# A change to a kernel

A Trainium2 kernel in raw Bass. Each change is traced through the code before it is run; then its result is given, and at the end why.

## The inputs

From the reference program:

~~~python
D_MODEL = 1024
BATCH = 1
SEQ = 256
DEPTH = 1
PLE_DIM = 256
SGU_CHUNK = 128
SGU_GROUPS = 8
SGU_WIDTH = D_MODEL
SGU_GROUP_DIM = SGU_WIDTH // SGU_GROUPS
ATT_HEADS = 16
HEAD_DIM = 64
ATT_WIDTH = ATT_HEADS * HEAD_DIM
MOBA_BLOCK = 256
MOBA_TOPK = 3
Q_CHUNK = 64
REL_BUCKETS = 32
REL_MAX_DIST = 1024
D_FF = 4 * D_MODEL
EPS = 1e-6
SPLITS = (SGU_WIDTH, SGU_WIDTH, ATT_WIDTH, ATT_WIDTH, ATT_WIDTH, D_MODEL, D_MODEL)
IN_COLS = sum(SPLITS)
_gather_blocks = jax.vmap(jax.vmap(lambda blocks, idx: blocks[idx]))
SSD_HEAD_DIM = 64
D_SSD = D_MODEL
SSD_HEADS = D_SSD // SSD_HEAD_DIM
SSD_GROUPS = 2
SSD_STATE = 128
CONV_K = 4
SSD_CHUNK = 128
CONV_CH = D_SSD + 2 * SSD_GROUPS * SSD_STATE
ATTN_HEAD_DIM = 64
D_ATTN = D_MODEL
ATTN_Q_HEADS = D_ATTN // ATTN_HEAD_DIM
ATTN_KV_HEADS = 2
Q_PER_KV = ATTN_Q_HEADS // ATTN_KV_HEADS
D_KV = ATTN_KV_HEADS * ATTN_HEAD_DIM
WINDOW = 128
ATTN_SCALE = ATTN_HEAD_DIM ** -0.5
D_MIX = D_SSD + D_ATTN
MOE_GROUPS = 8
TOP_K = 2
def setup_inputs(seed=0):
    out = dict(first_inputs(seed))
    for name, value in second_inputs(seed + 1).items():
        if name != "x":
            out[name + "_2"] = value
    return out
def setup_inputs(seed=0):
    import zlib
    import numpy as np
    out = dict(_drawn_inputs(seed))
    spreads = {}
    factors = {'ln_v_g': 3.988,
     'ln_v_b': 6.666,
     'norm_ple_g': 5.083,
     'conv_b_2': 2.727,
     'd_skip_2': 6.491,
     'ssd_norm_2': 3.778,
     'attn_sinks_2': 5.111,
     'attn_norm_2': 2.793,
     'norm_ffn_2': 4.178,
     'norm_final_2': 2.818}
    for name, (base, spread) in spreads.items():
        noise = np.random.default_rng([zlib.crc32(name.encode()), seed]).standard_normal(out[name].shape)
        drawn = base * np.exp(spread * noise) if base else spread * noise
        out[name] = __import__('jax').numpy.asarray(drawn.astype(out[name].dtype))
    for name, factor in factors.items():
        out[name] = (out[name] * factor).astype(out[name].dtype)
    return out
~~~

## The kernel

This version passes the check below. Parts that the changes do not touch are left out, as marked.

~~~python
from contextlib import ExitStack
import math
import numpy as np
import concourse.bass as bass
from concourse import mybir
F32 = mybir.dt.float32
F32R = mybir.dt.float32r
I32 = mybir.dt.int32
ALU = mybir.AluOpType
ACT = mybir.ActivationFunctionType
AX_X = mybir.AxisListType.X
P = 128
D = 1024
S = 256
MT = S // P
# ... lines 16 to 23 left out
CT = 12
TAPS = 4
NE, EG = 64, 8
FE = 512
# ... lines 28 to 33 stand in the diff
HALF = 2048
Q_SCALE = DH ** -0.5
PANELS = ([("v", 0), ("v", 1), ("u", 0), ("u", 1), ("q", 0), ("q", 1), ("k", 0), ("k", 1),
           ("va", 0), ("va", 1), ("gb", 0), ("gb", 1), ("ga", 0), ("ga", 1), ("wo", 0), ("wo", 1)]
# ... lines 38 to 59 left out
def program(nc, x_in, p_in, norm_mix_g, w_in, w_sgu, b_sgu, ln_v_g, ln_v_b, rel_bias, w_out, norm_ffn_g,
# ... lines 61 to 81 left out
    with ExitStack() as ctx:
        def sb(name, shape, dt=F32):
            return ctx.enter_context(nc.sbuf_tensor(name, shape, dt))
        def sem(name):
            return ctx.enter_context(nc.semaphore(name))
# ... lines 87 to 96 left out
        h_hi, heT, pick_r, pick_g, put, gates_seen, hT = in_turn(
# ... lines 98 to 101 left out
        hid_hi, hid_lo, t_hi, t_lo, xeT, _, h_e, y_lo, y_hi, areas = in_turn(
# ... lines 103 to 110 left out
        ident = sb("ident", [P, P])
# ... lines 112 to 118 left out
        stats = sb("stats", [P, 16])
# ... lines 120 to 130 left out
        def area(n, k=1):
            return areas[:, n:n + k, :].rearrange("p a n -> p (a n)")
# ... lines 133 to 136 left out
        xn = rows_area(9)
# ... lines 138 to 151 left out
        q2T, xraw, xc, sz = (cols_area(0), area(1, 2)[:, 0:CT * (S + TAPS - 1)].rearrange("p (c t) -> p c t", c=CT),
                             area(3, 2)[:, 0:CT * S].rearrange("p (c t) -> p c t", c=CT), rows_area(5))
        scale_row = area(6)[:, 0:S]
        xtok, xdt, y, att = rows_area(6), rows_area(7), rows_area(8), rows_area(9)
        k2T = area(4)[:, 1024:1536].rearrange("p (g t) -> p g t", g=2)
        v2 = area(4)[:, 1536:1792].rearrange("p (m c) -> p m c", m=MT)
        b_tok = area(4)[:, 1792:2048].rearrange("p (g n) -> p g n", g=2)
        dt_cols = area(3)[0:HEADS, 0:S]
        decay = area(1).rearrange("p (h l) -> p h l", h=HEADS)
        state = area(2)[:, 0:1024]
        xde = area(2)[:, 1024:2048]
# ... lines 163 to 169 stand in the diff
        gate_of_slot = stats[:, 0:1]
        logits = area(3)[:, 0:144].rearrange("p (m e) -> p m e", m=MT)
        one_hot = area(3)[:, 1100:1100 + 768].rearrange("p (n m e) -> p n m e", n=6, m=MT)
        marks, above_b, ones_b = (area(3)[:, 1100 + 128 * n:1100 + 128 * n + 64].bitcast(mybir.dt.bfloat16) for n in range(3))
        marks = marks.rearrange("p (m e) -> p m e", m=MT)
        def routing(at, *dims):
            n = MT * math.prod(dims)
            letters = "abc"[:len(dims)]
            spec = f"p (m {' '.join(letters)}) -> p m {' '.join(letters)}"
            return area(3)[:, at:at + n].rearrange(spec, m=MT, **dict(zip(letters, dims)))
# ... lines 180 to 184 left out
        banks = [ctx.enter_context(nc.psum_tensor(f"bank{b}", [P, 512], F32)) for b in range(8)]
# ... lines 186 to 190 left out
        gains_loaded, out_stored = sem("gains_loaded"), sem("out_stored")
# ... lines 192 to 196 left out
        rows_turned, cols_ready, ws_turned, wsT_ready = (sem("rows_turned"), sem("cols_ready"), sem("ws_turned"),
                                                         sem("wsT_ready"))
        line_ready, line_copied, p_turned, pT_ready = sem("line_ready"), sem("line_copied"), sem("p_turned"), sem("pT_ready")
        squares, mean_ready, root_ready, rstd_ready = sem("squares"), sem("mean_ready"), sem("root_ready"), sem("rstd_ready")
# ... lines 201 to 208 stand in the diff
        merged, x_ready, hid_squared, hid_rounded, hid_ready = (sem("merged"), sem("x_ready"), sem("hid_squared"),
                                                                sem("hid_rounded"), sem("hid_ready"))
        pT_rounded = sem("pT_rounded")
        proj_done, sink_ready = sem("proj_done"), sem("sink_ready")
# ... lines 213 to 223 left out
        pair_landed = {(w, e): sem(f"{w}{e}_landed") for w in ("gate", "odd_gate", "up", "down")
                       for e in range(2)}
        picked, gathered, xe_a, xe_d = sem("picked"), sem("gathered"), sem("xe_by_scalar"), sem("xe_by_vector")
        gated, upped, silu_ready, he_ready = sem("gated"), sem("upped"), sem("silu_ready"), sem("he_ready")
        he_turned, heT_ready, put_turned, put_ready = sem("he_turned"), sem("heT_ready"), sem("put_turned"), sem("put_ready")
# ... lines 229 to 236 stand in the diff
            count = [0]
            def link(ins):
                count[0] += 1
                ins.then_inc(step, 1)
                eng.wait_ge(step, count[0])
# ... lines 242 to 259 left out
        def expert_panel(w, e, odd):
            s = {"up": 0, "down": 2, "gate": 4}[w] + e
            place = area(6 + 2 * e, 2) if w == "gate" and not odd else slots[:, s, :]
            return place.rearrange("p (k n) -> p k n", k=4 if w == "down" else 8)
# ... lines 264 to 266 left out
        X_MLP, X_PLE, X_OUT1, X_MIX2, X_MOE = 4, 8, 10, 14, 18
# ... lines 268 to 276 left out
        def _(sp):
            sp.dma_start(x[:, :, :], x_in[0].rearrange("(m p) c -> p m c", p=P)).then_inc(x_loaded, 16)
            def load_rows():
# ... lines 280 to 282 left out
                sp.dma_start(final_rows, norm_final_g.rearrange("(c p) -> c p", p=P)).then_inc(rows_loaded, 16)
                for name, (first, n) in ROWS.items():
# ... lines 285 to 293 left out
                    sp.dma_start(small_rows[first:first + n], src).then_inc(rows_loaded, 16)
            for q in range(2 * NP):
                p, (kind, j) = q // 2, PANELS[q // 2]
                k = shape(p)[0] // 2
                if q >= RAW:
                    sp.wait_ge(w_ready, q - RAW + 1)
# ... lines 300 to 303 left out
                if q == 1:
                    sp.dma_start(table[0:BUCKETS, :], rel_bias).then_inc(table_loaded, 16)
                    sp.dma_start(area(6)[0:BUCKETS + 1, 0:LINE], bucket_of_line).then_inc(bucket_loaded, 16)
                    sp.dma_start(w_s, w_sgu[0].rearrange("g t s -> t g s")).then_inc(ws_loaded, 16)
                if q == 3:
                    sp.dma_start(ln_vecs[:, 0, :], ln_v_g.to_broadcast([P, D])).then_inc(ln_loaded, 16)
                    sp.dma_start(ln_vecs[:, 1, :], ln_v_b.to_broadcast([P, D])).then_inc(ln_loaded, 16)
                if q == 11:
                    for n, v in enumerate((dt_bias, a_log, d_skip, attn_sinks)):
                        sp.dma_start(heads4[:, n, :], v.to_broadcast([P, HEADS])).then_inc(heads_loaded, 16)
                    sp.dma_start(dtw[:, :, :], columns(w_in_2, 2560, HEADS)).then_inc(dtw_loaded, 16)
            def load(w, i, pair, odd, beyond):
                weights, used = {"gate": (w_gate, gated), "up": (w_up, upped), "down": (w_down, downed)}[w]
                tokens = [None if beyond is None else tokens_of(pair, e) for e in range(2)]
                if not isinstance(i, int) or (w == "gate" and i > 1) or (w != "gate" and i > 0):
                    sp.wait_ge(used, i - 1 if w == "gate" else i)
                for e in range(2):
                    if isinstance(i, int) and (w, i) == ("gate", 0):
                        sp.wait_ge(turned, 4 * T_SSD + 4)
                    elif isinstance(i, int) and (w, i, e) == ("up", 0, 0):
                        sp.wait_ge(w_ready, 2 * NP)
                    elif isinstance(i, int) and (w, i, e) in (("up", 0, 1), ("down", 0, 0)):
                        sp.wait_ge(panel_done, NP - 1)
                    elif isinstance(i, int) and (w, i) in (("down", 0), ("gate", 1)):
                        sp.wait_ge(panel_done, NP)
                    cond = {} if beyond is None else {"cond": tokens[e] > beyond}
                    sp.dma_start(expert_panel(w, e, odd), weights[0, 2 * pair + e].rearrange("(p k) n -> p k n", p=P),
                                 **cond).then_inc(pair_landed["odd_gate" if w == "gate" and odd else w, e], 16)
# ... lines 332 to 343 stand in the diff
            sp.wait_ge(marks_done, 1)
            fullest = sp.value_load(count_i[0:1, NE:NE + 1], min_val=0, max_val=S)
            rest_of_pass(0, 0)
            with sp.If(fullest > SLOTS):
                with sp.Fori(1, PASSES) as r:
                    for w in ("gate", "up", "down"):
# ... lines 350 to 359 stand in the diff
            for made in (ident[:, :], window[:, :]):
                nc.gpsimd.memset(made, 0.0)
            for made in (upper[:, :], above[:, :], one[:, :], ones[:, :]):
                link(nc.gpsimd.memset(made, 1.0))
            nc.gpsimd.affine_select(out=ident[:, :], in_=ident[:, :], compare_op=ALU.not_equal, fill=1.0, base=0,
# ... lines 365 to 384 left out
            pool.dma_start(final_g, norm_final_g.rearrange("(a n) -> a n", a=1).to_broadcast([P, D])).then_inc(final_loaded, 16)
            pool.dma_start(p_rows, p_in[0, 0].rearrange("(m p) c -> p m c", p=P)).then_inc(p_loaded, 16)
            for half in range(2):
                at = slice(512 * half, 512 * half + 512)
                pool.wait_ge(x_ready, X_MLP + 2 * half + 2)
                if half == 0:
                    pool.wait_ge(final_loaded, 16)
# ... lines 392 to 395 left out
            for m in range(MT):
                nc.gpsimd.tensor_scalar(x[:, m, :], xg[:, m, :], stats[:, 8 + m:9 + m], 1.0, ALU.mult, ALU.mult).then_inc(x_ready, 1)
            nc.gpsimd.memset(xraw[:, :, 0:TAPS - 1], 0.0).then_inc(pads_zero, 1)
            pool.wait_ge(row_ready, 1)
            for j in range(3):
                pool.wait_ge(emptied_a, emptied("a", AT["xbc", j]))
                part = xraw[:, 4 * j:4 * j + 2, TAPS - 1:]
                nc.gpsimd.tensor_tensor(part, part, scale_row.unsqueeze(1).to_broadcast([P, 2, S]), ALU.mult).then_inc(xbc_scaled, 1)
            pool.wait_ge(y_gated, 1)
            pool.dma_start(gains[:, 0, :], norm_ffn_2.to_broadcast([P, D])).then_inc(gains_loaded, 16)
# ... lines 406 to 412 stand in the diff
            for half in range(2):
                pool.wait_ge(x_ready, X_OUT1 + 2 * half + 2)
                for m in range(MT):
                    to, row, gain = (v.rearrange(order, k=KT)[:, :, 64 * half:64 * half + 64]
                                     for v, order in ((t_all[:, m, :], "t (k p) -> t k p"), (x[:, m, :], "t (p k) -> t k p"),
                                                      (gains[:, 0, :], "t (p k) -> t k p")))
# ... lines 419 to 423 left out
        def _(act):
            link = linker(act, act_step)
            act_ = nc.scalar.activation
            def sum_squares(src, n, squared, first=0):
                for i in range(D // n):
                    part = slice(n * i, n * i + n)
                    last = act_(squared[:, 0, part], src[:, 0, part], ACT.Square,
                                accum_out=stats[:, first + i:first + i + 1])
                last.then_inc(squares, 1)
# ... lines 433 to 435 left out
            def norm(t, n_stats):
                norms[0] += 1
                act.wait_ge(mean_ready, norms[0])
                act_(stats[:, 4:4 + n_stats], stats[:, 4:4 + n_stats], ACT.Sqrt).then_inc(root_ready, 1)
# ... lines 440 to 518 left out
            act_(xn[:, 1, :], x[:, 1, :], ACT.Copy, scale=stats[:, 9:10]).then_inc(xn_a, 1)
# ... lines 520 to 528 left out
            act_(stats[:, 14:16], stats[:, 14:16], ACT.Sqrt).then_inc(v_root, 1)
# ... lines 530 to 584 left out
            act.wait_ge(x_ready, X_PLE)
# ... lines 586 to 590 left out
            act_(stats[:, 4:8], stats[:, 4:8], ACT.Sqrt).then_inc(root_ready, 2)
# ... lines 592 to 613 left out
            for j in range(3):
                act.wait_ge(conv_ready, 4 * j + 4)
                part = xc[:, 4 * j:4 * j + 4, :].rearrange("p c t -> p (c t)")
                act_(part, part, ACT.Silu).then_inc(xc_ready, 1)
# ... lines 618 to 630 left out
            for n in range(8):
                act.wait_ge(seg_ready, n + 1)
                part = decay[:, 4 * (n % 4):4 * (n % 4) + 4, :].rearrange("p h l -> p (h l)")
                act_(part, part, ACT.Exp).then_inc(decay_exp, 1)
# ... lines 635 to 645 left out
            for half in range(2):
                turn(T_FFN2, (2 * half + 1,))
                for m in range(MT):
                    part = slice(512 * half, 512 * half + 512)
                    last = act_(rows_area(2)[:, m, part], x[:, m, part], ACT.Square,
                                accum_out=stats[:, 2 * half + m:2 * half + m + 1])
            last.then_inc(squares, 1)
            norm(T_FFN2, MT)
            act.wait_ge(rstd_ready, norms[0])
            for m in range(MT):
                act.wait_ge(t_made, 3 + m)
                link(act_(t_all[:, m, :], t_all[:, m, :], ACT.Copy, scale=stats[:, 8 + m:9 + m]))
                act_(t_hi[:, m, :], t_all[:, m, :], ACT.Copy).then_inc(t_rounded, 1)
            act.wait_ge(route_max, 1)
            act_(step_exp, steps, ACT.Exp)
            act_(group_exp, from_top, ACT.Exp).then_inc(route_exp, 1)
            def gather(couple, half, bank=0):
                act.wait_ge(gathered, 4 * couple + 2 * half + 1)
# ... lines 664 to 669 stand in the diff
                    gather(couple + 1, 0)
                act.wait_ge(he_turned, i + 1)
                act_(heT[:, :, :].rearrange("p c s -> p (c s)"), banks[2][:, :], ACT.Copy).then_inc(heT_ready, 1)
                act.wait_ge(put_turned, i + 1)
                if not first:
                    act.wait_ge(ye_d, i)
                act_(gates_seen[:, :], banks[3][:, 0:S], ACT.Copy, accum_out=gate_of_slot).then_inc(gate_kept, 1)
# ... lines 677 to 684 stand in the diff
            experts(0, 0, first=True)
            experts(0, 1)
            act.wait_ge(marks_done, 1)
            fullest = act.value_load(count_i[0:1, NE:NE + 1], min_val=0, max_val=S)
            with act.Fori(1, PAIRS // 2 - 1) as j:
                experts(j, 0)
                experts(j, 1)
            experts(PAIRS // 2 - 1, 0)
            experts(PAIRS // 2 - 1, 1, last=True)
            with act.If(fullest > SLOTS):
                with act.Fori(1, PASSES) as r:
                    gather(r * (PAIRS // 2), 0)
                    gather(r * (PAIRS // 2), 1, 2)
                    with act.Fori(0, PAIRS // 2 - 1) as j:
                        experts(r * (PAIRS // 2) + j, 0)
# ... lines 700 to 708 stand in the diff
            mm, turn_tile = nc.tensor.matmul, nc.tensor.transpose
            def banks_empty(p):
                for engine, s in (("a", emptied_a), ("d", emptied_d)):
                    if emptied(engine, p):
                        pe.wait_ge(s, emptied(engine, p))
            def turn(t, places=range(4)):
                src, _ = TURNS[t]
                for b in places:
                    for k in (2 * b, 2 * b + 1):
                        for m in range(MT):
                            at = S * (k % 2) + P * m
                            last = turn_tile(turn_bank(t, b)[:, at:at + P], src[:, m, P * k:P * k + P], ident[:, :])
# ... lines 721 to 723 left out
            def product(psum, a, a_at, b, b_at, start, stop, shared=False):
                for n, (i, j) in enumerate(((0, 0), (0, 1), (1, 0))):
                    last = mm(psum, a[i][a_at], b[j][b_at], start=(start and n == 0), stop=(stop and n == 2),
                              skip_group_check=shared)
# ... lines 728 to 759 left out
            def part(kind, j, half, quarters):
# ... lines 761 to 769 left out
            def scores(n, q, k, k_tile):
# ... lines 771 to 776 left out
                mm(bank[:, S:S + P], q[r, head // 2, 0:P], k[r, k_tile, 0:P], start=True, stop=True).then_inc(scored, 1)
# ... lines 778 to 784 left out
            def values(n, v, c0):
# ... lines 786 to 789 left out
                mm(bank[:, 448:512], softT[:, b, 128:256], v[:, 1, c0:c0 + DH], start=False, stop=True).then_inc(heads_out, 1)
# ... lines 791 to 793 left out
            turn_tile(banks[4][:, NROWS:NROWS + KT], final_rows, ident[0:KT, 0:KT]).then_inc(rows_turned, 1)
# ... lines 795 to 800 left out
            pe.wait_ge(table_ones, 1)
# ... lines 802 to 851 left out
            for j in range(8):
# ... lines 853 to 870 left out
                for k in range(KT):
                    if k % 4 == 0:
                        pe.wait_ge(w_ready, 2 * p + k // 4 + 1)
                    if j == 7 and k == 4:
                        pe.wait_ge(p_kept, 4)
                        pe.wait_ge(x_ready, 2)
# ... lines 877 to 884 left out
            pe.wait_ge(x_ready, X_MLP)
# ... lines 886 to 892 left out
            pe.wait_ge(x_ready, X_MLP + 2)
# ... lines 894 to 898 left out
            pe.wait_ge(x_ready, X_PLE)
# ... lines 900 to 1023 left out
            pe.wait_ge(x_ready, X_OUT1 + 2)
# ... lines 1025 to 1027 left out
            def route(half):
                pe.wait_ge(hT_d, 4 * T_FFN2 + half + 1)
                pe.wait_ge(hT_a, 4 * T_FFN2 + half + 1)
                for m in range(MT):
                    for k in range(4 * half, 4 * half + 4):
                        last = mm(banks[m][:, 0:72], hT[:, k, P * m:P * m + P], routerw[:, k, :], start=(k == 0), stop=(k == KT - 1))
                return last
            route(0)
# ... lines 1036 to 1044 stand in the diff
            mm(ranks[:, 0:NE], above_b, marks[:, 0, :], start=True, stop=True)
            mm(ranks[:, NE:2 * NE], ones_b, marks[:, 0, :], start=True, stop=False)
            mm(ranks[:, NE:2 * NE], above_b, marks[:, 1, :], start=False, stop=True)
            mm(ranks[:, 2 * NE:3 * NE], ones_b, marks[:, 0, :], start=True, stop=False)
            mm(ranks[:, 2 * NE:3 * NE], ones_b, marks[:, 1, :], start=False, stop=True).then_inc(ranks_made, 1)
            def gather(couple, half, first_bank=0):
                for b in range(2):
                    for k in range(4 * half + 2 * b, 4 * half + 2 * b + 2):
                        for m in range(MT):
                            for t in (t_hi, t_lo):
                                last = mm(banks[first_bank + b][:, S * (k % 2):S * (k % 2) + S], t[:, m, P * k:P * k + P],
# ... lines 1056 to 1067 stand in the diff
                pe.wait_ge(xe_a, 2 * couple + 2)
                pe.wait_ge(xe_d, 2 * couple + 2)
                for w, bank, done in (("gate", banks[2], gated), ("up", banks[3], upped)):
                    if w == "up" and not first_one:
                        pe.wait_ge(put_ready, i)
                    for e in range(2):
                        if w == "gate":
                            pe.wait_ge(pair_landed["odd_gate" if odd else w, e], 16 * (couple + 1))
# ... lines 1076 to 1081 stand in the diff
                    last.then_inc(done, 1)
                if not first_one:
                    pe.wait_ge(ye_a, 2 * i)
                    pe.wait_ge(ye_d, i)
                if odd and not last_one:
# ... lines 1087 to 1093 stand in the diff
                last.then_inc(he_turned, 1)
                pe.wait_ge(picked_g, couple + 1)
                for m in range(MT):
                    last = turn_tile(banks[3][:, P * m:P * m + P], pick_g[:, m, 2 * odd:2 * odd + 2, :].rearrange("p e s -> p (e s)"),
                                     ident[:, :])
                last.then_inc(put_turned, 1)
                if odd and not last_one:
                    pe.wait_ge(xe_a, 2 * couple + 3)
# ... lines 1102 to 1121 stand in the diff
                pe.wait_ge(marks_done, 1)
                gather(first, 1, 2)
                experts(first, 0, first_one=True)
                experts(first, 1)
            def rest_of_pass(first):
                with pe.Fori(1, PAIRS // 2 - 1) as j:
                    experts(first + j, 0)
                    experts(first + j, 1)
# ... lines 1130 to 1139 stand in the diff
            pe.wait_ge(marks_done, 1)
            fullest = pe.value_load(count_i[0:1, NE:NE + 1], min_val=0, max_val=S)
            rest_of_pass(0)
            with pe.If(fullest > SLOTS):
# ... lines 1144 to 1152 stand in the diff
            tt, ts, stt = nc.vector.tensor_tensor, nc.vector.tensor_scalar, nc.vector.scalar_tensor_tensor
            copy, recip = nc.vector.tensor_copy, nc.vector.reciprocal
            norms = [0]
            def sum_squares(src, n, squared, first=1):
                for i in range(D // n):
                    part = slice(n * i, n * i + n)
                    last = nc.vector.tensor_tensor_reduce(squared[:, 1, part], src[:, 1, part], src[:, 1, part], 1.0, 0.0,
                                                          ALU.mult, ALU.add, stats[:, first + i:first + i + 1])
                link(last)
            def rstd(n_stats, width, in_halves=False):
                norms[0] += 1
                dve.wait_ge(squares, norms[0])
                if in_halves:
                    link(tt(stats[:, 0:n_stats], stats[:, 0:n_stats], stats[:, n_stats:2 * n_stats], ALU.add))
                ts(stats[:, 4:4 + n_stats], stats[:, 0:n_stats], 1.0 / width, EPS, ALU.mult, ALU.add).then_inc(mean_ready, 1)
                dve.wait_ge(root_ready, norms[0])
                recip(stats[:, 8:8 + n_stats], stats[:, 4:4 + n_stats]).then_inc(rstd_ready, 1)
                dve.wait_ge(rstd_ready, norms[0])
# ... lines 1171 to 1194 left out
            def hidden(j, next_split):
                dve.wait_ge(emptied_a, emptied("a", AT["ff1", j]))
                for b in range(2):
                    part = hid[:, 1024 * (j % 2) + 512 * b:1024 * (j % 2) + 512 * b + 512]
                    tt(part, part, part, ALU.mult).then_inc(hid_squared, 1)
                split_panel(next_split)
                for b in range(2):
                    part = hid[:, 1024 * (j % 2) + 512 * b:1024 * (j % 2) + 512 * b + 512]
# ... lines 1203 to 1205 left out
                    tt(rest, part, rounded, ALU.subtract).then_inc(hid_ready, 1)
# ... lines 1207 to 1229 left out
            def head_scores(n):
# ... lines 1231 to 1236 left out
                if n < HEADS:
                    tt(soft[:, b, 0:S], bank[:, 0:S], mask, ALU.add)
                    tt(soft[:, b, S:384], bank[:, S:384], own, ALU.add).then_inc(scores_taken, 1)
                else:
                    stt(soft[:, b, 0:S], bank[:, 0:S], mix_scale[:, 1:2], mask, ALU.mult, ALU.add)
                    stt(soft[:, b, S:384], bank[:, S:384], mix_scale[:, 0:1], own, ALU.mult, ALU.add).then_inc(scores_taken, 1)
# ... lines 1243 to 1259 left out
            nc.vector.memset(table[BUCKETS:BUCKETS + 1, :], 1.0).then_inc(table_ones, 1)
# ... lines 1261 to 1263 left out
            ts(xn[:, 0, :], x[:, 0, :], stats[:, 8:9], None, ALU.mult).then_inc(xn_d, 1)
            dve.wait_ge(rows_turned, 1)
            copy(cols[:, :], banks[4][:, 0:NROWS + KT]).then_inc(cols_ready, 1)
# ... lines 1267 to 1274 left out
            copy(soft[0:HEADS, :, :].rearrange("p a b -> p (a b)")[:, 0:LINE], banks[5][0:HEADS, :]).then_inc(line_copied, 1)
            dve.wait_ge(ws_turned, 1)
            copy(w_sT[:, 0:4, :].rearrange("p g t -> p (g t)"), banks[6][:, :])
            copy(w_sT[:, 4:8, :].rearrange("p g t -> p (g t)"), banks[7][:, :]).then_inc(wsT_ready, 1)
# ... lines 1279 to 1287 left out
            ts(stats[:, 14:16], stats[:, 14:16], 1.0 / D, EPS, ALU.mult, ALU.add).then_inc(v_mean, 1)
# ... lines 1289 to 1293 left out
            for m in range(MT):
                vm = v_rows[:, m, :]
                link(stt(vm, vm, stats[:, 14 + m:15 + m], ln_vecs[:, 0, :], ALU.mult, ALU.mult))
                tt(vm, vm, ln_vecs[:, 1, :], ALU.add).then_inc(v_normed, 1)
# ... lines 1298 to 1316 left out
            def merge(half):
# ... lines 1318 to 1323 left out
                tt(yb[:, :, at], yb[:, :, at], u_rows[:, :, at], ALU.add).then_inc(merged, 1)
# ... lines 1325 to 1357 left out
            def add_mlp(half):
                dve.wait_ge(panel_done, AT["ff2", 6 + half] + 1)
                for m in range(MT):
                    part = x[:, m, 512 * half:512 * half + 512]
                    stt(part, banks[4 + 2 * m + half][:, :], ffn_scale[:, m:m + 1], part, ALU.mult, ALU.add).then_inc(x_ready, 1)
# ... lines 1363 to 1369 left out
            dve.wait_ge(x_ready, X_MLP)
# ... lines 1371 to 1375 left out
            def add_ple(half):
# ... lines 1377 to 1379 left out
                for m in range(MT):
                    dve.wait_ge(emptied_a, emptied("a", AT["pg", half]) - 1 + m)
                    link(tt(gate_rows[:, m, at], gate_rows[:, m, at], p_proj[:, m, at], ALU.mult))
                    tt(x[:, m, at], x[:, m, at], gate_rows[:, m, at], ALU.add).then_inc(x_ready, 1)
# ... lines 1384 to 1390 left out
            dve.wait_ge(x_ready, X_PLE)
# ... lines 1392 to 1396 left out
            dve.wait_ge(squares, norms[0])
# ... lines 1398 to 1400 left out
            ts(stats[:, 6:8], stats[:, 6:8], 1.0 / D, EPS, ALU.mult, ALU.add).then_inc(mean_ready, 2)
# ... lines 1402 to 1407 left out
            copy(scale_row, banks[5][:, 0:S]).then_inc(row_ready, 1)
# ... lines 1409 to 1419 left out
            stt(dts[:, 1], dts[:, 0], -1.0, dts[:, 0], ALU.mult, ALU.max).then_inc(dt_in, 1)
# ... lines 1421 to 1423 left out
            ts(dts[:, 3], dts[:, 2], 1.0, None, ALU.add).then_inc(dt_in, 1)
# ... lines 1425 to 1468 left out
            for b in (0, 2):
                dve.wait_ge(x_turned, b + 1)
                copy(xtok[:, b // 2, 0:512], banks[b][:, :]).then_inc(xtok_d, 1)
# ... lines 1472 to 1502 left out
            def decays(n):
                m, q = n // 4, n % 4
                dve.wait_ge(decay_exp, n + 1)
                part = decay[:, 4 * q:4 * q + 4, :]
                tt(part, part, cbm[:, m, q // 2:q // 2 + 1, :].to_broadcast([P, 4, P]), ALU.mult).then_inc(decay_ready, 1)
            for m in range(MT):
# ... lines 1509 to 1516 left out
                for half in range(2):
                    part = y[:, m, 512 * half:512 * half + 512]
# ... lines 1519 to 1536 left out
            for m in range(MT):
                for g in range(SSD_G):
                    part = y[:, m, 512 * g:512 * g + 512]
# ... lines 1540 to 1543 left out
            dve.wait_ge(x_ready, X_OUT1)
            for half in range(2):
                dve.wait_ge(panel_done, NP - 1 + half)
                for m in range(MT):
                    part = x[:, m, 512 * half:512 * half + 512]
                    tt(part, banks[4 + 2 * m + half][:, :], part, ALU.add).then_inc(x_ready, 1)
# ... lines 1550 to 1583 left out
            def finish_routing():
                link(nc.vector.tensor_reduce(gate_sum[:, 0, :], ranks[:, 2 * NE:3 * NE], AX_X, ALU.max))
                copy(count_i[:, 0:NE], ranks[:, 2 * NE:3 * NE])
                copy(count_i[:, NE:NE + 1], gate_sum[:, 0, :]).then_inc(marks_done, 1)
# ... lines 1588 to 1602 left out
            def choose(couple, at_pair, first=False):
                if not first:
                    dve.wait_ge(gathered, 4 * couple)
                    dve.wait_ge(picked_g, couple)
                at = bass.ds(at_pair * 4, 4)
                tt(pick_r[:, :, :, :], slots4, place[:, :, at].unsqueeze(3).to_broadcast([P, MT, 4, SLOTS]), ALU.is_equal).then_inc(picked, 1)
            def choose_gates(couple, at_pair):
                at = bass.ds(at_pair * 4, 4)
                dve.wait_ge(picked, couple + 1)
                tt(pick_g[:, :, :, :], pick, one_hot[:, 3][:, :, at].unsqueeze(3).to_broadcast([P, MT, 4, SLOTS]), ALU.mult).then_inc(picked_g, 1)
            def gather(couple, half, bank=1):
                dve.wait_ge(gathered, 4 * couple + 2 * half + 2)
                copy(xeT[:, 4 * half + 2:4 * half + 4].rearrange("p k o s -> p (k o s)"), banks[bank][:, :]).then_inc(xe_d, 1)
            def experts(couple, at_pair, odd, first=False, last=False):
                i = 2 * couple + odd
                if not odd and not last:
                    choose(couple + 1, at_pair + 1)
                dve.wait_ge(silu_ready, i + 1)
                dve.wait_ge(upped, i + 1)
                tt(h_e[:, :], banks[3][:, :], h_e[:, :], ALU.mult).then_inc(he_ready, 1)
                if odd and not last:
                    gather(couple + 1, 0)
                    gather(couple + 1, 1)
                    dve.wait_ge(put_turned, i + 1)
                    choose_gates(couple + 1, at_pair + 1)
                dve.wait_ge(gate_kept, i + 1)
# ... lines 1629 to 1639 stand in the diff
            gather(0, 0)
            gather(0, 1, 3)
            choose_gates(0, 0)
            experts(0, 0, 0, first=True)
            experts(0, 0, 1)
            fullest = dve.value_load(count_i[0:1, NE:NE + 1], min_val=0, max_val=S)
            with dve.Fori(1, PAIRS // 2 - 1) as j:
                experts(j, j, 0)
                experts(j, j, 1)
            experts(PAIRS // 2 - 1, PAIRS // 2 - 1, 0, last=True)
            experts(PAIRS // 2 - 1, PAIRS // 2 - 1, 1, last=True)
            with dve.If(fullest > SLOTS):
                for r in range(1, PASSES):
                    couples = PAIRS // 2
                    ts(place, place, -float(SLOTS), None, ALU.add).then_inc(moved, 1)
                    dve.wait_ge(moved, r)
# ... lines 1656 to 1658 left out
                    choose_gates(r * couples, 0)
                    with dve.Fori(0, couples - 1) as j:
                        experts(r * couples + j, j, 0)
# ... lines 1662 to 1676 stand in the diff
        'attn_norm_2', 'w_out_2', 'norm_ffn_2', 'w_router_group_2', 'w_router_expert_2', 'w_gate_2', 'w_up_2',
        'w_down_2', 'norm_final_2']
def bucket_line():
    distance = np.arange(LINE) - (P - 1)
# ... lines 1681 to 1684 left out
    line = np.zeros((BUCKETS + 1, LINE), np.float32)
# ... lines 1686 to 1701 left out
~~~

## The check

Each version is built for the chip and then run in the instruction-level simulator with its race detector on. The run must end, and the outputs must be finite and agree with the reference within bounds. A version can fail by a data race, a semaphore race, a deadlock, NaN or inf, wrong values, a read of memory that it has not written, or a refusal by the build. The simulator fills memory that was never written with NaN and refuses most reads of bytes that still belong to an earlier tile.

## Change 1, to the kernel above

~~~diff
--- before.py
+++ after.py
@@ -28,6 +28,7 @@
 SLOTS = 64
 PAIRS = NE // 2
 PASSES = S // SLOTS
+EARLY = 20
 EPS = 1e-6
 MASKED = -1e30
 RAW = 3
@@ -163,7 +164,6 @@
         cbm = sb("cbm_all", [P, 512])[:, :].rearrange("p (m g l) -> p m g l", m=MT, g=2)
         dts = dts_all[:, :].rearrange("p (n m h) -> p n m h", n=16, m=MT)
         t_all = rows_area(1)
-        zeros = area(4)[:, 0:256].bitcast(mybir.dt.bfloat16)
         gains = rows_area(5)
         routerw = area(4)[:, 512:512 + KT * (EG + NE)].rearrange("p (k n) -> p k n", k=KT)
         pick = pick_r[:, :, :, :].bitcast(F32)
@@ -201,8 +201,7 @@
         xn_a, xn_d, turned, hT_a, hT_d = sem("xn_by_scalar"), sem("xn_by_vector"), sem("turned"), sem("hT_by_scalar"), sem("hT_by_vector")
         v_mean, v_root, v_normed = sem("v_mean"), sem("v_root"), sem("v_normed")
         xg_ready = sem("xg_ready")
-        table_ones, final_loaded, zeros_made, picked_g, moved = (sem("table_ones"), sem("final_loaded"), sem("zeros_made"),
-                                                                 sem("picked_g"), sem("moved"))
+        table_ones, final_loaded, picked_g, moved = (sem("table_ones"), sem("final_loaded"), sem("picked_g"), sem("moved"))
         sgu_mixed, ya_ready = sem("sgu_mixed"), sem("ya_ready")
         scored, scores_taken, peak_ready, probs_ready = sem("scored"), sem("scores_taken"), sem("peak_ready"), sem("probs_ready")
         probs_turned, softT_ready, heads_out, heads_kept = sem("probs_turned"), sem("softT_ready"), sem("heads_out"), sem("heads_kept")
@@ -229,8 +228,10 @@
         gate_kept, flags_made = sem("gate_kept"), sem("flags_made")
         mix_gain, p_kept, row_made, row_ready, xbc_scaled = (sem("mix_gain"), sem("p_kept"), sem("row_made"), sem("row_ready"),
                                                              sem("xbc_scaled"))
-        downed, ye_a, ye_d, scattered, y_summed = sem("downed"), sem("ye_by_scalar"), sem("ye_by_vector"), sem("scattered"), sem("y_summed")
+        downed, ye_a, ye_d, scattered = sem("downed"), sem("ye_by_scalar"), sem("ye_by_vector"), sem("scattered")
         out_ready = sem("out_ready")
+        last_landed = {w: sem(f"last_{w}_rest_landed") for w in ("up", "down")}
+        half_downed, half_rounded, half_scattered = sem("half_downed"), sem("half_rounded"), sem("half_scattered")
         def col(name, k):
             return cols[:, ROWS[name][0] + k:ROWS[name][0] + k + 1]
         def linker(eng, step):
@@ -332,12 +333,32 @@
             def tokens_of(pair, e):
                 return sp.value_load(count_i[0:1, bass.ds(2 * pair + e, 1)], min_val=0, max_val=S)
             def rest_of_pass(first, beyond):
-                with sp.Fori(0, PAIRS // 2 - 1) as j:
+                def next_load(w, i):
+                    load(w, first + i, i, i % 2, beyond)
+                with sp.Fori(0, EARLY // 2) as j:
                     for n in (0, 1):
                         for w, ahead in (("gate", 2), ("up", 1), ("down", 1)):
                             load(w, 2 * j + n + ahead + first, 2 * j + n + ahead, (n + ahead) % 2, beyond)
-                for w in ("up", "down"):
-                    load(w, first + PAIRS - 1, PAIRS - 1, 1, beyond)
+                for i in (EARLY + 1, EARLY + 2):
+                    next_load("up", i)
+                    next_load("gate", i + 1)
+                    next_load("down", i)
+                next_load("up", EARLY + 3)
+                next_load("down", EARLY + 3)
+                for i in range(EARLY + 4, PAIRS - 1):
+                    next_load("gate", i)
+                    next_load("up", i)
+                    next_load("down", i)
+                next_load("gate", PAIRS - 1)
+                for w, weights, used in (("up", w_up, upped), ("down", w_down, downed)):
+                    tokens = [tokens_of(PAIRS - 1, e) for e in range(2)]
+                    sp.wait_ge(used, first + PAIRS - 1)
+                    k = 2 if w == "down" else 4
+                    for half in range(2):
+                        for e in range(2):
+                            source = weights[0, 2 * (PAIRS - 1) + e].rearrange("(p k) n -> p k n", p=P)
+                            sp.dma_start(expert_panel(w, e, 1)[:, k * half:k * half + k, :], source[:, k * half:k * half + k, :],
+                                         cond=tokens[e] > beyond).then_inc(last_landed[w] if half else pair_landed[w, e], 16)
             for w in ("gate", "up", "down"):
                 load(w, 0, 0, 0, None)
             load("gate", 1, 1, 1, None)
@@ -350,10 +371,11 @@
                         load(w, r * PAIRS, 0, 0, r * SLOTS)
                     load("gate", r * PAIRS + 1, 1, 1, r * SLOTS)
                     rest_of_pass(r * PAIRS, r * SLOTS)
-            for m in range(MT):
-                sp.wait_ge(out_ready, m + 1)
-                sp.dma_start(out[0, P * m:P * m + P, :], xn[:, m, :]).then_inc(out_stored, 16)
-            sp.wait_ge(out_stored, 16 * MT)
+            for n in range(2 * MT):
+                m, part = n // 2, slice(512 * (n % 2), 512 * (n % 2) + 512)
+                sp.wait_ge(out_ready, n + 1)
+                sp.dma_start(out[0, P * m:P * m + P, part], xn[:, m, part]).then_inc(out_stored, 16)
+            sp.wait_ge(out_stored, 32 * MT)
         @block.gpsimd
         def _(pool):
             link = linker(pool, pool_step)
@@ -406,7 +428,6 @@
             pool.dma_start(gains[:, 1, :], norm_final.rearrange("(a n) -> a n", a=1).to_broadcast([P, D])).then_inc(gains_loaded, 16)
             pool.dma_start(routerw[:, :, 0:EG], columns(w_router_group, 0, EG)).then_inc(router_loaded, 16)
             pool.dma_start(routerw[:, :, EG:], columns(w_router_expert, 0, NE)).then_inc(router_loaded, 16)
-            nc.gpsimd.memset(area(4)[:, 0:256], 0.0).then_inc(zeros_made, 1)
             nc.gpsimd.tensor_copy(above_b, above[:, :]).then_inc(flags_made, 1)
             nc.gpsimd.tensor_copy(ones_b, ones[:, :]).then_inc(flags_made, 1)
             pool.wait_ge(gains_loaded, 32)
@@ -664,6 +685,7 @@
                 act_(xeT[:, 4 * half:4 * half + 2].rearrange("p k o s -> p (k o s)"), banks[bank][:, :], ACT.Copy).then_inc(xe_a, 1)
             def experts(couple, odd, first=False, last=False):
                 i = 2 * couple + odd
+                closing = odd and last
                 act.wait_ge(gated, i + 1)
                 act_(h_e[:, :], banks[2][:, :], ACT.Silu).then_inc(silu_ready, 1)
                 if odd and not last:
@@ -677,8 +699,11 @@
                 if odd and not last:
                     gather(couple + 1, 1)
                 act.wait_ge(gate_kept, i + 1)
-                act.wait_ge(downed, i + 1)
                 for half in range(2):
+                    if closing and half == 0:
+                        act.wait_ge(half_downed, couple + 1)
+                    else:
+                        act.wait_ge(downed, i + 1)
                     act_(y_hi[:, 512 * half:512 * half + 512], banks[half][:, :], ACT.Copy, scale=gate_of_slot).then_inc(ye_a, 1)
             gather(0, 0)
             gather(0, 1, 2)
@@ -700,9 +725,13 @@
                         experts(r * (PAIRS // 2) + j, 1)
                     experts(r * (PAIRS // 2) + (PAIRS // 2 - 1), 0)
                     experts(r * (PAIRS // 2) + (PAIRS // 2 - 1), 1, last=True)
+                act.wait_ge(scattered, PAIRS * PASSES)
             load_roots()
-            act.wait_ge(x_ready, X_MOE)
-            sum_squares(x, D, xn)
+            act.wait_ge(half_scattered, 1)
+            for m in range(MT):
+                act_(xn[:, m, 0:512], banks[4 + 2 * m][:, :], ACT.Square, accum_out=stats[:, m:m + 1])
+            act.wait_ge(scattered, PAIRS)
+            act_(xn[:, 0, 512:], banks[5][:, :], ACT.Square, accum_out=stats[:, 2:3]).then_inc(squares, 1)
             norm(None, MT)
         @block.tensor
         def _(pe):
@@ -1036,9 +1065,8 @@
             pe.wait_ge(x_ready, X_MIX2)
             turn(T_FFN2, (2, 3))
             route(1).then_inc(routed, 1)
-            pe.wait_ge(zeros_made, 1)
             for b in range(4):
-                mm(banks[4 + b][:, :], zeros[:, 0:P], zeros, start=True, stop=False)
+                mm(banks[4 + b][:, :], ident[:, :], x[:, b // 2, 512 * (b % 2):512 * (b % 2) + 512], start=True, stop=False)
             pe.wait_ge(marks_ready, 1)
             pe.wait_ge(flags_made, 2)
             ranks = banks[3]
@@ -1056,12 +1084,27 @@
                                           pick_r[:, m, :, :].rearrange("p e s -> p (e s)"),
                                           start=(m == 0 and t is t_hi), stop=(m == 1 and t is t_lo))
                     last.then_inc(gathered, 1)
-            def scatter(i):
+            def scatter_half(half, m):
+                for y in (y_hi, y_lo):
+                    last = mm(banks[4 + 2 * m + half][:, :], put[:, m, :], y[:, 512 * half:512 * half + 512],
+                              start=False, stop=False, skip_group_check=True)
+                return last
+            def scatter():
                 for m in range(MT):
                     for half in range(2):
-                        for y in (y_hi, y_lo):
-                            last = mm(banks[4 + 2 * m + half][:, :], put[:, m, :], y[:, 512 * half:512 * half + 512],
-                                      start=False, stop=False)
+                        last = scatter_half(half, m)
+                last.then_inc(scattered, 1)
+            def last_scatter(final):
+                pe.wait_ge(put_ready, 2 * final + 2)
+                pe.wait_ge(ye_a, 4 * final + 3)
+                pe.wait_ge(half_rounded, final + 1)
+                for m in range(MT):
+                    last = scatter_half(0, m)
+                last.then_inc(half_scattered, 1)
+                pe.wait_ge(ye_a, 4 * final + 4)
+                pe.wait_ge(ye_d, 2 * final + 2)
+                for m in range(MT):
+                    last = scatter_half(1, m)
                 last.then_inc(scattered, 1)
             def experts(couple, odd, first_one=False, last_one=False):
                 i = 2 * couple + odd
@@ -1076,6 +1119,8 @@
                         else:
                             pe.wait_ge(pair_landed[w, e], 16 * (i + 1))
                     for k in range(KT):
+                        if w == "up" and last_one and k == 4:
+                            pe.wait_ge(last_landed[w], 2 * (couple + 1))
                         for e in range(2):
                             last = mm(bank[SLOTS * e:SLOTS * e + SLOTS, :], xeT[:, k, odd, SLOTS * e:SLOTS * e + SLOTS],
                                       expert_panel(w, e, odd)[:, k, :], start=(k == 0), stop=(k == KT - 1))
@@ -1087,7 +1132,7 @@
                     pe.wait_ge(picked, couple + 2)
                     gather(couple + 1, 0)
                 if not odd and not first_one:
-                    scatter(i - 1)
+                    scatter()
                 pe.wait_ge(he_ready, i + 1)
                 for c in range(4):
                     last = turn_tile(banks[2][:, P * c:P * c + P], h_e[:, :].rearrange("s (p c) -> s c p", c=4)[:, c, :], ident[:, :])
@@ -1102,20 +1147,35 @@
                     pe.wait_ge(xe_d, 2 * couple + 3)
                     gather(couple + 1, 1)
                 if odd:
-                    scatter(i - 1)
+                    scatter()
                 pe.wait_ge(heT_ready, i + 1)
                 if odd and not last_one:
                     pe.wait_ge(xe_a, 2 * couple + 4)
                     pe.wait_ge(xe_d, 2 * couple + 4)
                 for e in range(2):
                     pe.wait_ge(pair_landed["down", e], 16 * (i + 1))
-                for c in range(4):
+                def down(c, half):
+                    for e in range(2):
+                        last = mm(banks[half][SLOTS * e:SLOTS * e + SLOTS, :], heT[:, c, SLOTS * e:SLOTS * e + SLOTS],
+                                  expert_panel("down", e, odd)[:, c, 512 * half:512 * half + 512],
+                                  start=(c == 0), stop=(c == 3))
+                    return last
+                for c in range(2):
                     for half in range(2):
-                        for e in range(2):
-                            last = mm(banks[half][SLOTS * e:SLOTS * e + SLOTS, :], heT[:, c, SLOTS * e:SLOTS * e + SLOTS],
-                                      expert_panel("down", e, odd)[:, c, 512 * half:512 * half + 512],
-                                      start=(c == 0), stop=(c == 3))
-                last.then_inc(downed, 1)
+                        down(c, half)
+                if odd and last_one:
+                    pe.wait_ge(last_landed["down"], 2 * (couple + 1))
+                    for half in range(2):
+                        down(2, half)
+                        if half == 0:
+                            down(3, 0).then_inc(half_downed, PAIRS // 2)
+                        else:
+                            down(3, 1).then_inc(downed, 1)
+                else:
+                    for half in range(2):
+                        down(2, half)
+                    down(3, 0)
+                    down(3, 1).then_inc(downed, 1)
             def start_pass(first):
                 pe.wait_ge(picked, first + 1)
                 gather(first, 0)
@@ -1130,10 +1190,7 @@
                 final = first + (PAIRS // 2 - 1)
                 experts(final, 0)
                 experts(final, 1, last_one=True)
-                pe.wait_ge(put_ready, 2 * final + 2)
-                pe.wait_ge(ye_a, 4 * final + 4)
-                pe.wait_ge(ye_d, 2 * final + 2)
-                scatter(2 * final + 1)
+                last_scatter(final)
             pe.wait_ge(t_rounded, MT)
             pe.wait_ge(t_ready, MT)
             start_pass(0)
@@ -1144,9 +1201,6 @@
                 with pe.Fori(1, PASSES) as r:
                     start_pass(r * (PAIRS // 2))
                     rest_of_pass(r * (PAIRS // 2))
-            for b in range(4):
-                last = mm(banks[4 + b][:, :], zeros[:, 0:P], zeros, start=False, stop=True)
-            last.then_inc(y_summed, 1)
         @block.vector
         def _(dve):
             link = linker(dve, dve_step)
@@ -1629,11 +1683,12 @@
                 if not first:
                     dve.wait_ge(scattered, i)
                 ts(put[:, :, :].rearrange("p m t -> p (m t)"), banks[3][:, 0:S], 0.0, None, ALU.is_gt).then_inc(put_ready, 1)
-                dve.wait_ge(downed, i + 1)
                 for half in range(2):
                     dve.wait_ge(ye_a, 2 * i + half + 1)
                     last_part = stt(y_lo[:, 512 * half:512 * half + 512], banks[half][:, :], gate_of_slot,
                                     y_hi[:, 512 * half:512 * half + 512].bitcast(F32), ALU.mult, ALU.subtract)
+                    if odd and last and half == 0:
+                        last_part.then_inc(half_rounded, PAIRS // 2)
                 last_part.then_inc(ye_d, 1)
             choose(0, 0, True)
             finish_routing()
@@ -1662,15 +1717,15 @@
                         experts(r * couples + j, j, 1)
                     experts(r * couples + couples - 1, couples - 1, 0, last=True)
                     experts(r * couples + couples - 1, couples - 1, 1, last=True)
-            dve.wait_ge(y_summed, 1)
-            for b in range(4):
-                part = x[:, b // 2, 512 * (b % 2):512 * (b % 2) + 512]
-                tt(part, banks[4 + b][:, :], part, ALU.add).then_inc(x_ready, 1)
-            dve.wait_ge(x_ready, X_MOE)
-            sum_squares(x, D, xn)
-            rstd(MT, D)
-            for m in range(MT):
-                stt(xn[:, m, :], x[:, m, :], stats[:, 8 + m:9 + m], gains[:, 1, :], ALU.mult, ALU.mult).then_inc(out_ready, 1)
+                dve.wait_ge(scattered, PAIRS * PASSES)
+            dve.wait_ge(scattered, PAIRS)
+            link(copy(xn[:, 1, 512:], banks[7][:, :]))
+            link(nc.vector.tensor_tensor_reduce(area(8)[:, 0:512], xn[:, 1, 512:], xn[:, 1, 512:], 1.0, 0.0, ALU.mult, ALU.add,
+                                                stats[:, 3:4]))
+            rstd(MT, D, in_halves=True)
+            for n in range(2 * MT):
+                m, part = n // 2, slice(512 * (n % 2), 512 * (n % 2) + 512)
+                stt(xn[:, m, part], banks[4 + n][:, :], stats[:, 8 + m:9 + m], gains[:, 1, part], ALU.mult, ALU.mult).then_inc(out_ready, 1)
 _INS = ['x', 'p', 'norm_mix_g', 'w_in', 'w_sgu_spatial', 'b_sgu_spatial', 'ln_v_g', 'ln_v_b', 'rel_bias', 'w_out',
         'norm_ffn_g', 'w_ff1', 'w_ff2', 'norm_ple_g', 'w_ple_gate', 'w_ple_proj', 'norm_final_g', 'norm_mix_2',
         'w_in_2', 'conv_w_2', 'conv_b_2', 'dt_bias_2', 'a_log_2', 'd_skip_2', 'ssd_norm_2', 'attn_sinks_2',
~~~

### Trace

1. Hunks in order.
 - `EARLY = 20` is added. `zeros` in area 4 and the semaphores `zeros_made` and `y_summed` go.
 - `last_landed`, `half_downed`, `half_rounded` and `half_scattered` are added.
 - SP: the loop ends at 10 trips, the remaining loads are unrolled, the last up and down panels arrive in two halves, and the output is stored in four pieces.
 - Pool: the memset of `zeros` goes.
 - ACT: `closing` waits on `half_downed`. The final squares read banks 4, 6 and 5 and write `stats[:, 0:3]`.
 - PE: banks 4..7 are seeded with `ident` times `x`; scatter is split in halves; down is reordered; the closing zero matmuls go.
 - DVE: the `downed` wait goes, `half_rounded` is added, and the final norm reads PSUM directly.

2. SP coverage. NE = 64 gives PAIRS = 32. Trips j = 0..9 load gate 2..21, up 1..20 and down 1..20. Then come up 21, gate 22, down 21, up 22, gate 23, down 22, up 23, down 23, then gate/up/down for 24..30, then gate 31, then up and down 31 in halves. Nothing is skipped or doubled.

3. Could SP and PE block each other? Gate 24 sits behind down 23, which waits `downed` ≥ 23, meaning expert pair 22 is finished. Pair 22 needs gate, up and down 22, all issued before. Up 31 waits `upped` ≥ 31 and down 31 waits `downed` ≥ 31; pair 30's panels are already issued. There is no cycle.

4. Landing counts. For pair 31 each `pair_landed[w, e]` gets 16 from the first half, reaching 16*32, which is what PE waits for. `last_landed[w]` gets 16 from each of two DMAs, 32 in total; PE waits `2 * (couple + 1)` = 32 at couple 15, and 64 at couple 31. Only the full sum satisfies it, so two DMAs sharing the semaphore do no harm. PE waits before k = 4 (up, k halves of 4) and before c = 2 (down, k halves of 2), matching the slices.

5. The seed. PE has waited `x_ready` ≥ X_MIX2 = 14, which is all four adds after X_OUT1 = 10, so `x` is complete and the old reads of banks 4..7 by those adds are over. `route(1)` waits for the transposed copies. Operands are fp32 in SBUF with 512 columns, one bank each. Bank 4+b takes `x[:, b // 2, 512 * (b % 2)...]`, the same layout as `banks[4 + 2 * m + half]`. Later matmuls use `start=False`, so they add to the seed: by the PSUM page of the Trainium skill, bits set by the first matmul make later ones accumulate. The group is never stopped, but `last_mm` has no effect on the chip, and the scatter matmuls carry `skip_group_check=True`. What the builder thinks of an open group is not visible.

6. Half counts. `half_downed` grows by 16 at couple 15, and ACT waits `couple + 1` = 16. `half_rounded` grows by 16, and PE waits `final + 1` = 16. In the next pass both are 32 against 32. Increments above 1 on compute instructions already stand in the kernel (`then_inc(mean_ready, 2)`).

7. Last down. Order is c = 0, 1 for both halves, then (2,0), (3,0), (2,1), (3,1). Bank 0 is complete at `half_downed`; ACT then reads bank 0 while PE writes bank 1. DVE dropped its `downed` wait, but `ye_a` ≥ 2i+half+1 comes from an ACT instruction that itself waited for that bank. That closes it.

8. Number of scatters. Pair 1 scatters 0, pair 2 scatters 1, ..., pair 31 scatters 30, and `last_scatter` does 31, giving `scattered` = 32 = PAIRS. With four passes it reaches 128 = PAIRS * PASSES. ACT and DVE wait for those totals.

9. Now the early part of the final norm. ACT runs
 `act.wait_ge(half_scattered, 1)` and then
 `act_(xn[:, m, 0:512], banks[4 + 2 * m][:, :], ACT.Square, accum_out=stats[:, m:m + 1])`.
 Against PE's writes the banks are safe: 4 and 6 have had their last scatter, while PE writes 5 and 7. `xn` is area 9, part of the even gate panel of e = 1; pair 30's gate matmuls precede in PE order. What of the accumulator output? For m = 0 it writes `stats[:, 0:1]`, and `gate_of_slot = stats[:, 0:1]` is the same column. Who still reads that column?

10. Readers in pair 31. ACT's own two copies with `scale=gate_of_slot` read that column. DVE reads it in both `stt(y_lo[...], banks[half], gate_of_slot, ...)`. Half 0 signals `half_rounded`; half 1 waits `ye_a` ≥ 64 and signals `ye_d` = 32.
 PE's chain to `half_scattered`: `put_ready` ≥ 32, `ye_a` ≥ 63, `half_rounded` ≥ 16, then four matmuls. The wait on `ye_d` ≥ 32 stands only after `half_scattered` has been incremented.
 So DVE's half 1 read of `stats[:, 0]` has no edge to ACT's write. Any other edge? ACT's `wait_ge(ye_d, i)` in `experts` covers only pair 30. `load_roots` is left out, but it is an unchanged helper also defined before. `wait_ge(scattered, PAIRS)` comes after the m = 0 and m = 1 squares. In the earlier version this write followed `x_ready`, hence `y_summed`, hence `ye_d`.

11. Does the overflow branch hide it? Inside `If(fullest > SLOTS)` ACT waits `scattered` ≥ 128, which would order everything. It is taken only if one expert has more than 64 of 256 tokens; 512 choices over 64 experts average 8, so the branch is probably skipped and the pair stays unordered. Probable timing favours DVE, since ACT's square must follow four matmuls, so values may be right, but the detector looks for an order.

12. The rest of the final norm. `stats` 0 and 1 hold half 0 of m = 0, 1; 2 and 3 hold half 1. `in_halves=True` adds them properly. ACT reads bank 5 and DVE bank 7. `area(8)` as scratch is a finished gate panel. The final `stt` takes one PSUM operand, bank 4+n, after `squares`. Four stores give 64 = 32 * MT.

13. SP now holds many unrolled `value_load`s, about sixty in a pass; whether registers suffice is not visible. Weighing: counts and values hold. The one fault traced is the unordered pair on `stats[:, 0]`: ACT's accumulator write against DVE's last scalar read of `gate_of_slot`. The forecast is a data race report.

Verdict before the run: it fails with a data race (chance of passing: 17 in 100).

### Result

The version failed with a data race.

~~~text
RaceCondition: Single-core race (core 0)
WRITE(stats) without proper synchronization with prior op READ(stats) which is DVE instruction #915, but this WRITE is only synchronized with DVE instructions through #914.
Prior Instruction I-11179 : DVE TensorScalarPtr wait:S[ye_by_scalar]>=64 out=[dt.float32r@y_lo_set+512:[[1024, 128], [1, 512]]] in=[dt.float32@bank1_set:[[512, 128], [1, 512]], dt.float32@stats_set:[[16, 128], [1, 1]], dt.float32@y_hi_set+512:[[1024, 128], [1, 512]]] op0=AluOpType.mult reverse0=False op1=AluOpType.subtract reverse1=False apply_transpose=False is_tensor_scalar_addr=False is_scalar_tensor_tensor=True is_tensor_tensor_scan=False negate_second_output=False  update:S[ye_by_vector]++1
Current Instruction I-4361 : ACT Activation wait:S[half_scattered]>=1 out=[dt.float32@areas_set+18432:[[20480, 128], [1, 512]], dt.float32@stats_set:[[16, 128], [1, 1]]] in=[dt.float32@bank4_set:[[512, 128], [1, 512]], 0, 1, 0] func=ActivationFunctionType.Square 
~~~

## Why change 1 failed

Another version passed the same check. Against the failing version:

~~~diff
--- before.py
+++ after.py
@@ -167,7 +167,7 @@
         gains = rows_area(5)
         routerw = area(4)[:, 512:512 + KT * (EG + NE)].rearrange("p (k n) -> p k n", k=KT)
         pick = pick_r[:, :, :, :].bitcast(F32)
-        gate_of_slot = stats[:, 0:1]
+        gate_of_slot = stats[:, 12:13]
         logits = area(3)[:, 0:144].rearrange("p (m e) -> p m e", m=MT)
         one_hot = area(3)[:, 1100:1100 + 768].rearrange("p (n m e) -> p n m e", n=6, m=MT)
         marks, above_b, ones_b = (area(3)[:, 1100 + 128 * n:1100 + 128 * n + 64].bitcast(mybir.dt.bfloat16) for n in range(3))
@@ -1084,10 +1084,11 @@
                                           pick_r[:, m, :, :].rearrange("p e s -> p (e s)"),
                                           start=(m == 0 and t is t_hi), stop=(m == 1 and t is t_lo))
                     last.then_inc(gathered, 1)
-            def scatter_half(half, m):
+            reopened = [False]
+            def scatter_half(half, m, closing=False):
                 for y in (y_hi, y_lo):
                     last = mm(banks[4 + 2 * m + half][:, :], put[:, m, :], y[:, 512 * half:512 * half + 512],
-                              start=False, stop=False, skip_group_check=True)
+                              start=False, stop=closing and y is y_lo, skip_group_check=reopened[0])
                 return last
             def scatter():
                 for m in range(MT):
@@ -1099,12 +1100,12 @@
                 pe.wait_ge(ye_a, 4 * final + 3)
                 pe.wait_ge(half_rounded, final + 1)
                 for m in range(MT):
-                    last = scatter_half(0, m)
+                    last = scatter_half(0, m, True)
                 last.then_inc(half_scattered, 1)
                 pe.wait_ge(ye_a, 4 * final + 4)
                 pe.wait_ge(ye_d, 2 * final + 2)
                 for m in range(MT):
-                    last = scatter_half(1, m)
+                    last = scatter_half(1, m, True)
                 last.then_inc(scattered, 1)
             def experts(couple, odd, first_one=False, last_one=False):
                 i = 2 * couple + odd
@@ -1197,6 +1198,7 @@
             pe.wait_ge(marks_done, 1)
             fullest = pe.value_load(count_i[0:1, NE:NE + 1], min_val=0, max_val=S)
             rest_of_pass(0)
+            reopened[0] = True
             with pe.If(fullest > SLOTS):
                 with pe.Fori(1, PASSES) as r:
                     start_pass(r * (PAIRS // 2))
~~~

The race is on column 0 of `stats`. The code sets `gate_of_slot = stats[:, 0:1]`, and the new final squares write `accum_out=stats[:, m:m + 1]`, so m = 0 writes that column.

ACT starts this write after `act.wait_ge(half_scattered, 1)`. PE's path to that increment waits for `put_ready`, for `ye_a` at 4*15+3 = 63, and for `half_rounded`, which DVE raises at its half 0 `stt` of pair 31. DVE's half 1 `stt` reads the same scalar after `ye_a` reaches 2*31+1+1 = 64. It raises `ye_d`, which PE awaits only after incrementing `half_scattered`. Nothing therefore orders that read before the write. This matches the message: the read is DVE #915 and the write is synchronised through #914, likely the half 0 `stt`.

The original kernel had the same column, but ACT first waited `act.wait_ge(x_ready, X_MOE)`, which followed `y_summed` and so `ye_d`.

The line `gate_of_slot = stats[:, 12:13]` cures it, because the write and read no longer share bytes. The `stop` and `reopened` edits do not touch this pair.

The deciding rule is in the Trainium skill's architecture page: engines are ordered only by semaphores, and unsynchronised access to the same memory is a real hazard. A chip could scale `y_lo` wrongly. The timing seems to favour DVE, and harm there is not run.

The trace in hindsight. The forecast was right. Step 10 decided it: it followed PE's waits before `half_scattered` and found that `ye_d` ≥ 32 comes too late. 

Step 10 passes over the left-out `load_roots`, and step 11 guesses that the overflow branch is skipped; the reported race fits both.

The result settles that the build accepts the unrolled loads of step 13 and the open group of step 5. It does not show whether the open group would have passed later checks: the passing version closes the group as well as moving the column, and moving the column alone is not run.

To carry over. When a final reduction is started on an earlier, half-done signal, list every small scratch column that it writes and check that the last reader on each engine, the writing one included, precedes that signal, not only that the large banks are finished.
